# A change to a kernel

A Trainium2 kernel in raw Bass. Each change is traced through the code before it is run; then its result is given, and at the end why.

## The inputs

From the reference program:

~~~python
D_MODEL = 1024
BATCH = 1
SEQ = 256
DEPTH = 1
CHUNK = 64
LEFT_CHUNKS = 8
BAND = LEFT_CHUNKS + 1
ATTN_HEADS = 8
HEAD_DIM = 64
ATTN_WIDTH = ATTN_HEADS * HEAD_DIM
REL_MAX = 256
REL_SIZE = (CHUNK - 1) + REL_MAX + 1
SSM_WIDTH = D_MODEL // 2
SSM_GROUP = 16
SSM_GROUPS = SSM_WIDTH // SSM_GROUP
SSM_STATE = 64
DT_MIN = 0.001
DT_MAX = 0.1
N_BRANCHES = 2
IN_WIDTH = 3 * ATTN_WIDTH + SSM_WIDTH + N_BRANCHES * D_MODEL
N_EXPERTS = 32
TOP_K = 4
D_EXPERT = D_MODEL
SWIGLU_LIMIT = 7.0
SWIGLU_ALPHA = 1.702
EXPERT_BLOCK = 256
LN_EPS = 1e-5
DEEPNORM_ALPHA = (2 * DEPTH) ** 0.25
DEEPNORM_BETA = (8 * DEPTH) ** -0.25
NEG_INF = -1e30
kernel_name = "streaming_hybrid_relattn_s5_moe"
~~~

The reference program's inputs, by name, type and shape:

~~~text
x: float32 [1, 256, 1024]
ln_in_g: float32 [1024]
ln_in_b: float32 [1024]
w_in: float32 [1, 1024, 4096]
b_gate: float32 [1, 2048]
rel_bias: float32 [1, 8, 320]
lam_re: float32 [1, 32, 64]
lam_im: float32 [1, 32, 64]
log_dt: float32 [1, 32]
ssm_b_re: float32 [1, 32, 64, 16]
ssm_b_im: float32 [1, 32, 64, 16]
ssm_c_re: float32 [1, 32, 16, 64]
ssm_c_im: float32 [1, 32, 16, 64]
ssm_d: float32 [1, 512]
w_glu: float32 [1, 512, 1024]
w_up_attn: float32 [1, 512, 1024]
w_up_ssm: float32 [1, 512, 1024]
w_o: float32 [1, 1024, 1024]
ln1_g: float32 [1, 1024]
ln1_b: float32 [1, 1024]
router_w: float32 [1, 1024, 32]
router_b: float32 [1, 32]
w_gate_up: float32 [1, 32, 1024, 2048]
b_gate_up: float32 [1, 32, 2048]
w_down: float32 [1, 32, 1024, 1024]
b_down: float32 [1, 32, 1024]
ln2_g: float32 [1, 1024]
ln2_b: float32 [1, 1024]
~~~

## The kernel

This version passes the check below. Parts that the changes do not touch are left out, as marked.

~~~python
from contextlib import ExitStack
import numpy as np
import concourse.bass as bass
from concourse import mybir
F32 = mybir.dt.float32
I32 = mybir.dt.int32
U32 = mybir.dt.uint32
ALU = mybir.AluOpType
ACT = mybir.ActivationFunctionType
AX_X = mybir.AxisListType.X
P = 128
T = 256
TT = T // P
D = 1024
KD = D // P
AW = 512
KA = AW // P
HEADS, HD = 8, 64
CHUNK = 64
REL = 320
GS = 16
NST = 64
ST = 16
E = 32
# ... lines 25 to 27 left out
PAIRS = E // 2
# ... lines 29 to 33 left out
TWO_PI = 6.2831845
INV_2PI = float(1.0 / (2.0 * np.pi))
GELU_A, GELU_C = 0.044715, 0.7978845608028654
FAR = 1000.0
# ... lines 38 to 44 stand in the diff
        def sb(name, shape, dt=F32):
            return ctx.enter_context(nc.sbuf_tensor(name, shape, dt))
        def sem(name):
            return ctx.enter_context(nc.semaphore(name))
        gu_ring = sb("gu_ring", [P, 2, KD, 2 * D])
        dn_ring = sb("dn_ring", [P, KD, D])
        stream = [gu_ring[:, 0, 2 * s:2 * s + 2, :].rearrange("p a n -> p (a n)") for s in range(4)]
# ... lines 52 to 58 stand in the diff
        ct_raw = bc_raw[:, 512:1024].rearrange("p (r i c) -> p r i c", r=2, i=ST)
# ... lines 60 to 66 stand in the diff
        V = dn[:, 3072:4096].rearrange("p (a n) -> p a n", a=TT)
        relb = dn[:, 4096:6144].rearrange("p (h j) -> p h j", h=HEADS)
        CT = dn[:, 6144:7168].rearrange("p (r i c) -> p r i c", r=2, i=ST)
        uT = dn[:, 7168:8192].rearrange("p (b t) -> p b t", b=4)
# ... lines 71 to 76 left out
        s_re = wide[:, 0:1024].rearrange("p (i t) -> p i t", i=4)
# ... lines 78 to 84 stand in the diff
        sel4 = [wide[:, 1536:1792].rearrange("p (q c) -> p q c", q=4), wide[:, 1792:2048].rearrange("p (q c) -> p q c", q=4)]
        mid = sb("mid", [P, 3072])
        z_re = mid[:, 0:1024].rearrange("p (i t) -> p i t", i=4)
        z_im = mid[:, 1024:2048].rearrange("p (i t) -> p i t", i=4)
        tmp = mid[:, 2048:3072].rearrange("p (i t) -> p i t", i=4)
        S1 = mid[:, 0:2048].rearrange("p (h k) -> p h k", h=HEADS)
        S0 = mid[:, 2048:3072].rearrange("p (h k) -> p h k", h=HEADS)
        rows = mid[:, 0:2048].rearrange("p (r d) -> p r d", r=2)
        actT = mid[:, 0:512].rearrange("p (k c) -> p k c", k=4)
        ysb = mid[:, 512:1024]
# ... lines 95 to 97 left out
        bdn = mid[:, 2048:3072]
        ln2_rows = [hT_mem[:, 1024:2048], mid[:, 2048:3072]]
        attnT_m = sb("attnT", [P, 1024])
        attnT = attnT_m[:, :].rearrange("p (j t) -> p j t", j=KA)
        GTz = attnT_m[:, :].rearrange("p (a f t) -> p a f t", a=2, f=2)
        consts = sb("consts", [P, O_END])
        ident = consts[:, O_ID:O_ID + 128]
# ... lines 105 to 111 stand in the diff
        gx = sb("gx", [P, TT, ROUNDS * E])
        decay = sb("decay", [P, ST])
        turn = sb("turn", [P, ST])
# ... lines 115 to 119 left out
        psums = sb("psums", [P, 2, HEADS])
# ... lines 121 to 125 left out
        mask = sb("mask", [P, TT, E])
# ... lines 127 to 133 stand in the diff
        ones = sb("ones", [P, P])
        ps = [ctx.enter_context(nc.psum_tensor(f"ps{i}", [P, 512], F32)) for i in range(8)]
        psA, psB, psY, psM = ps[4], ps[5], ps[6], ps[7]
        x_in = [sem(f"x_in{i}") for i in range(TT)]
        const_in, cols_in, bc_in, relb_in, rb_in = (sem(n) for n in ("const_in", "cols_in", "bc_in", "relb_in", "rb_in"))
        rw_in, lnin_in, ln1_in, bgu_in, bdn_in, ln2_in = (sem(n) for n in ("rw_in", "lnin_in", "ln1_in", "bgu_in", "bdn_in", "ln2_in"))
        w_loaded = [sem(f"w_loaded{s}") for s in range(4)]
        gu_loaded = [[sem(f"gu_loaded{a}_{k}") for k in range(KD)] for a in range(2)]
        dn_loaded = [sem(f"dn_loaded{j}") for j in range(4)]
        vec_chain, act_chain, pool_chain = sem("vec_chain"), sem("act_chain"), sem("pool_chain")
        xhat_ready, hT_psum, hT_act, hT_vec = sem("xhat_ready"), sem("hT_psum"), sem("hT_act"), sem("hT_vec")
# ... lines 145 to 153 stand in the diff
        mix_ready, wo_done, h1_ready, h1T_psum, h1T_act, h1T_vec = (sem(n) for n in ("mix_ready", "wo_done", "h1_ready", "h1T_psum", "h1T_act", "h1T_vec"))
        ln1_done = sem("ln1_done")
        logit_psum, top_ready, topexp, mask_ready, pos_psum, gd_ready, gdT_psum, gdT_ready = (
            sem(n) for n in ("logit_psum", "top_ready", "topexp", "mask_ready", "pos_psum", "gd_ready", "gdT_psum", "gdT_ready"))
        gd_zero, bdn_zero = sem("gd_zero"), sem("bdn_zero")
        gdT_used, var_ready, rstd_ready = sem("gdT_used"), sem("var_ready"), sem("rstd_ready")
        slots_ready, count_ready, pad_ready = sem("slots_ready"), sem("count_ready"), sem("pad_ready")
        gtz_zero = sem("gtz_zero")
        p_ready, gather_psum, xt_ready = sem("p_ready"), sem("gather_psum"), sem("xt_ready")
        sel_ready, gu_done, gu_used, dn_used = sem("sel_ready"), sem("gu_done"), sem("gu_used"), sem("dn_used")
        pg_ready, gt_psum, gt_ready = sem("pg_ready"), sem("gt_psum"), sem("gt_ready")
# ... lines 165 to 173 stand in the diff
        blocks += [w.rearrange("(k p) n -> p k n", p=P) for w in (w_glu, w_us, w_ua)]
        blocks += [w_o[:, c:c + 512].rearrange("(k p) n -> p k n", p=P) for c in (0, 512)]
# ... lines 176 to 182 stand in the diff
        def gu_src(e, k):
# ... lines 184 to 187 left out
        @block.sync
# ... lines 189 to 195 stand in the diff
                for a in range(2):
                    ks = slice(a * nk // 2, (a + 1) * nk // 2)
                    sp.dma_start(dst[:, ks, :], src[:, ks, :]).then_inc(w_loaded[i % 4], 16)
            for tt in range(TT):
                sp.dma_start(h[:, tt, :], x[tt * P:(tt + 1) * P, :]).then_inc(x_in[tt], 16)
# ... lines 201 to 204 left out
            for a in range(2):
                sp.dma_start(relb[CHUNK * a:CHUNK * a + CHUNK, :, :],
                             bass.AP(tensor=rel_bias.tensor, offset=0, ap=[[1, CHUNK], [REL, HEADS], [1, 256]])).then_inc(relb_in, 16)
            for i in range(4, len(blocks)):
                load_block(i)
            def load_gu(e, a, k):
                sp.dma_start(gu_ring[:, a, k, :], gu_src(e, k)).then_inc(gu_loaded[a][k], 16)
# ... lines 212 to 222 stand in the diff
            sp.wait_ge(proj_done, G_END)
            load_gu(0, 0, 4)
            load_gu(0, 0, 5)
            sp.wait_ge(mix_ready, KD)
# ... lines 227 to 277 left out
        def _(act):
            chain = [0]
            def link(ins):
                chain[0] += 1
                ins.then_inc(act_chain, 1)
                act.wait_ge(act_chain, chain[0])
# ... lines 284 to 296 stand in the diff
                link(act.activation(sinT[:, b], sinT[:, b], ACT.Sin, scale=TWO_PI))
                link(act.activation(cosT[:, b], cosT[:, b], ACT.Square))
                act.activation(cosT[:, b], cosT[:, b], ACT.Copy, scale=-2.0, bias=1.0).then_inc(table_ready, 1)
            for k in (0, 1, 4, 5):
# ... lines 301 to 306 stand in the diff
                src = bank_of(g)
# ... lines 308 to 318 stand in the diff
                    a, c = divmod(g - G_V, 2)
                    ins = act.activation(V[:, a, c * 256:(c + 1) * 256], src, ACT.Copy)
# ... lines 321 to 336 left out
            for g in range(G_GATE + 4, G_GATE + 12):
# ... lines 338 to 344 stand in the diff
                a, Sx = ((0, S0), (1, S1))[i // 2]
# ... lines 346 to 354 stand in the diff
                act.activation(dst.rearrange("p h t -> p (h t)"), ps[2 + i][:, :], ACT.Copy).then_inc(pt_act, 1)
            for tt in range(TT):
                act.wait_ge(h1T_psum, 2 * tt + 2)
                act.activation(h1T[:, 4:8, tt * P:(tt + 1) * P], ps[2 * tt + 1][:, :].rearrange("p (k t) -> p k t", k=4), ACT.Copy).then_inc(h1T_act, 1)
# ... lines 359 to 365 stand in the diff
                act.activation(XT[:, 4 * i:4 * i + 4, :].rearrange("p k c -> p (k c)"), bank[:, :], ACT.Copy).then_inc(xt_ready, 1)
            def pair_work(it):
                for a in range(2):
                    n = it * 2 + a
                    act.wait_ge(xg_ready, n + 1)
                    act.activation(sig, xg, ACT.Sigmoid, scale=SWALPHA).then_inc(sig_ready, 1)
                    if a == 1:
                        act.wait_ge(gather_psum, it * 2 + 3)
                        act.activation(XT[:, 0:4, :].rearrange("p k c -> p (k c)"), psM[:, :], ACT.Copy).then_inc(xt_ready, 1)
                    act.wait_ge(gt_psum, n + 2)
                    act.activation(GTz[0:64, a, 0, :], psY[0:64, 0:256], ACT.Copy).then_inc(gt_ready, 1)
                    act.activation(GTz[64:128, a, 1, :], psY[64:128, 0:256], ACT.Copy).then_inc(gt_ready, 1)
                    act.wait_ge(at_psum, n + 1)
                    act.activation(actT[:, :, :].rearrange("p k c -> p (k c)"), psY[:, :], ACT.Copy).then_inc(at_ready, 1)
                    if a == 1:
                        act.wait_ge(gather_psum, it * 2 + 4)
                        act.activation(XT[:, 4:8, :].rearrange("p k c -> p (k c)"), psA[:, :], ACT.Copy).then_inc(xt_ready, 1)
# ... lines 383 to 393 left out
        def _(pool):
            chain = [0]
            def link(ins):
                chain[0] += 1
                ins.then_inc(pool_chain, 1)
                pool.wait_ge(pool_chain, chain[0])
            norms = [0]
            def inverse_deviation(tt):
# ... lines 402 to 408 stand in the diff
            for tt in range(TT):
                inverse_deviation(tt)
            pool.wait_ge(const_in, 16)
# ... lines 412 to 419 stand in the diff
            ci = lamw[:, 13, :].unsqueeze(2).to_broadcast([P, ST, GS])
# ... lines 421 to 432 left out
            for r in range(2):
                pool.dma_start(rows[:, r, :], lnrows_d[r:r + 1, :].to_broadcast([P, D])).then_inc(lnin_in, 16)
            pool.memset(bdn[E:2 * E, :], 0.0).then_inc(bdn_zero, 1)
            pool.memset(bdn[2 * E:P, :], 0.0).then_inc(bdn_zero, 1)
            pool.dma_start(bdn[0:E, :], bdn_d).then_inc(bdn_in, 16)
            pool.wait_ge(bdn_zero, 2)
# ... lines 439 to 456 stand in the diff
            def pair_work(it, pair):
                for a in range(2):
                    n, e = it * 2 + a, pair * 2 + a
                    pool.wait_ge(gu_done, n + 1)
                    picked = ident.rearrange("p (q e) -> p q e", q=4)[:, :, bass.ds(e, 1)].to_broadcast([P, 4, CAP])
                    pool.tensor_tensor(sel4[a], picked, ones[:, 0:CAP].unsqueeze(1).to_broadcast([P, 4, CAP]), ALU.mult).then_inc(sel_ready, 1)
            with pool.Fori(0, PAIRS) as it:
                pair_work(it, it)
            pool.wait_ge(count_ready, 1)
            fullest = pool.value_load(cint[0:1, 0:1], min_val=0, max_val=T)
            with pool.If(fullest > CAP):
                with pool.Fori(1, ROUNDS) as rnd:
# ... lines 469 to 475 left out
        def _(dve):
            chain = [0]
            def link(ins):
                chain[0] += 1
                ins.then_inc(vec_chain, 1)
                dve.wait_ge(vec_chain, chain[0])
# ... lines 482 to 554 left out
            def ssm_block(b):
                dve.wait_ge(table_ready, b + 1)
                dve.wait_ge(bu_psum, b + 1)
                cs, sn = cosT[:, b], sinT[:, b]
                for j in range(2):
                    re = ps[2 + j][:, :].rearrange("p (i t) -> p i t", i=2)
                    im = ps[4 + j][:, :].rearrange("p (i t) -> p i t", i=2)
                    v = slice(2 * j, 2 * j + 2)
                    chain[0] += 4
                    dve.tensor_tensor(z_re[:, v], re, cs[:, v], ALU.mult).then_inc(vec_chain, 1)
                    dve.tensor_tensor(tmp[:, v], im, sn[:, v], ALU.mult).then_inc(vec_chain, 1)
                    dve.tensor_tensor(z_im[:, v], im, cs[:, v], ALU.mult).then_inc(vec_chain, 1)
                    dve.wait_ge(vec_chain, chain[0] - 1)
                    dve.tensor_tensor(z_re[:, v], z_re[:, v], tmp[:, v], ALU.add).then_inc(vec_chain, 1)
                    dve.wait_ge(vec_chain, chain[0])
                    dve.tensor_tensor(tmp[:, v], re, sn[:, v], ALU.mult).then_inc(bu_used, 1)
                    dve.wait_ge(bu_used, 2 * b + j + 1)
                    link(dve.tensor_tensor(z_im[:, v], z_im[:, v], tmp[:, v], ALU.subtract))
                for zz in (z_re, z_im):
                    for i in range(4):
                        n = 4 * b + i
                        dve.tensor_tensor_scan(zz[:, i], decay[:, n:n + 1].to_broadcast([P, T]), zz[:, i], 0.0,
                                               ALU.mult, ALU.add).then_inc(vec_chain, 1)
                        chain[0] += 1
                dve.wait_ge(vec_chain, chain[0])
# ... lines 580 to 613 left out
            for a, Sx in ((1, S1), (0, S0)):
                for c in range(2):
                    nk = CHUNK * (2 * a + c + 1)
# ... lines 617 to 623 stand in the diff
                        src = src[q, :].rearrange("p (h k) -> p h k", h=hs)[:, :, 0:nk]
                        dve.tensor_tensor(Sx[q, hh, 0:nk], src, relb[q, hh, rev], ALU.add).then_inc(score_used, 1)
            dve.wait_ge(score_used, 12)
            for a, Sx in ((0, S0), (1, S1)):
                link(dve.tensor_reduce(negmax[:, a, :], Sx, AX_X, ALU.max))
# ... lines 629 to 644 stand in the diff
            for n in range(4):
                gated_ssm(n)
            for i in (0, 2, 4):
                dve.wait_ge(pt_psum, i + 1)
                dst = (PT0[:, 2 * i:2 * i + 2, :] if i < 4 else PT1[:, 4 * (i - 4):4 * (i - 4) + 4, :])
# ... lines 650 to 652 left out
            for i in range(2):
                dve.wait_ge(pv_psum, i + 1)
                dve.tensor_copy(attnT[:, 2 * i:2 * i + 2, :].rearrange("p j t -> p (j t)"), ps[2 + i][:, :]).then_inc(attn_ready, 1)
            gated_ssm(6)
            gated_ssm(7)
            for n in range(8):
                dve.wait_ge(proj_done, G_UA + n + 1)
# ... lines 660 to 666 stand in the diff
            def new_h(tt):
# ... lines 668 to 725 left out
            def pair_work(it):
                for a in range(2):
                    n = it * 2 + a
                    dve.wait_ge(gt_psum, n + 1)
                    for tt in range(TT):
                        dve.tensor_scalar(PG[:, tt, :], slots, posx[:, tt, bass.ds(n, 1)], gx[:, tt, bass.ds(n, 1)],
                                          ALU.is_equal, ALU.mult).then_inc(pg_ready, 1)
                    if a == 0:
                        dve.wait_ge(gather_psum, it * 2 + 2)
                        next_rows(it + 1)
                    dve.wait_ge(gu_done, n + 3)
                    dve.tensor_scalar(xg, psA[:, :], LIMIT, None, ALU.min).then_inc(xg_ready, 1)
                    dve.tensor_scalar(xl, psB[:, :], LIMIT, -LIMIT, ALU.min, ALU.max).then_inc(ab_free, 1)
                    dve.wait_ge(xg_ready, n + 1)
                    dve.wait_ge(ab_free, n + 2)
                    dve.scalar_tensor_tensor(out=xl, in0=xl, scalar=1.0, in1=xg, op0=ALU.add, op1=ALU.mult).then_inc(lin_ready, 1)
                    dve.wait_ge(lin_ready, n + 1)
                    dve.wait_ge(sig_ready, n + 1)
                    dve.tensor_tensor(xl, xl, sig, ALU.mult).then_inc(act_ready, 1)
                    dve.wait_ge(dn_used, n * 4 + 4)
                    dve.tensor_copy(ysb, psY[:, :]).then_inc(y_ready, 1)
# ... lines 747 to 761 left out
        def _(pe):
            pe.wait_ge(const_in, 16)
            for tt in range(TT):
                pe.wait_ge(xhat_ready, tt + 1)
                for k in range(KD):
                    c = (k % 2) * 256 + tt * P
# ... lines 768 to 781 stand in the diff
                wv = stream[blk % 4].rearrange("p (k n) -> p k n", k=KD)
# ... lines 783 to 788 left out
            def inputs_of_states(b):
                if b == 0:
                    pe.wait_ge(bt_ready, 2)
# ... lines 792 to 801 stand in the diff
                if b % 2:
                    pe.wait_ge(y_used, b)
                if b == 0:
                    pe.wait_ge(ct_ready, 1)
# ... lines 806 to 821 left out
            from_h(G_GATE + 4, 5)
            outputs_of_states(2)
# ... lines 824 to 848 stand in the diff
            for i in range(4):
# ... lines 850 to 869 left out
                    ins.then_inc(pv_psum, 1)
# ... lines 871 to 879 stand in the diff
                wo = stream[blk % 4].rearrange("p (k n) -> p k n", k=KD)
# ... lines 881 to 890 left out
            def route(tt):
                pe.wait_ge(h1T_act, tt + 1)
                pe.wait_ge(h1T_vec, tt + 1)
# ... lines 894 to 899 stand in the diff
            out_projection(1, 0)
            transpose_h1(0)
            out_projection(1, 1, range(4))
# ... lines 903 to 913 stand in the diff
            pe.matmul(ps[6][:, E:2 * E], ones[:, :], mask[:, 0, :], start=True, stop=False)
            pe.matmul(ps[6][:, E:2 * E], upper, mask[:, 1, :], start=False, stop=True)
            pe.matmul(ps[6][:, 2 * E:3 * E], ones[:, :], mask[:, 0, :], start=True, stop=False)
            pe.matmul(ps[6][:, 2 * E:3 * E], ones[:, :], mask[:, 1, :], start=False, stop=True).then_inc(pos_psum, 1)
# ... lines 918 to 924 left out
            for tt in range(TT):
                pe.transpose(psB[:, 256 + tt * P:256 + (tt + 1) * P], Gd[:, tt, :], ident).then_inc(gdT_psum, 1)
# ... lines 927 to 943 stand in the diff
                for tt in range(TT):
# ... lines 945 to 951 stand in the diff
                        pe.wait_ge(xt_ready, it * 2 + 2)
                    pe.wait_ge(ab_free, n + 1)
                    for i, k in enumerate(K_ORDER):
                        pe.wait_ge(gu_loaded[a][k], it * 16 + 16)
                        for q in range(4):
                            bank, hf = (psA, psB)[q // 2], q % 2
                            ins = pe.matmul(bank[64 * hf:64 * hf + 64, :], XT[:, k, CAP * a:CAP * a + CAP], gu_ring[:, a, k, q * 512:(q + 1) * 512],
                                            start=(i == 0), stop=False, skip_group_check=True)
                        ins.then_inc(gu_used, 1)
                    pe.wait_ge(sel_ready, n + 1)
                    for q in range(4):
# ... lines 963 to 968 stand in the diff
                    for tt in range(TT):
                        ins = pe.transpose(psY[:, tt * P:(tt + 1) * P], PG[:, tt, :], ident)
                    ins.then_inc(gt_psum, 1)
                    if a == 0:
                        pe.wait_ge(p_ready, it * 4 + 8)
                        pe.wait_ge(xt_ready, it * 2 + 2)
                        gather(0, psM)
                    pe.wait_ge(act_ready, n + 1)
                    pe.wait_ge(gt_ready, n * 2 + 2)
                    for j in range(4):
                        ins = pe.transpose(psY[:, j * P:(j + 1) * P], xl[:, j * P:(j + 1) * P], ident)
                    ins.then_inc(at_psum, 1)
                    if a == 1:
                        gather(1, psA)
                    pe.wait_ge(at_ready, n + 1)
                    for i, j in enumerate(J_ORDER):
                        pe.wait_ge(dn_loaded[j], n * 16 + 16)
                        for k in (2 * j, 2 * j + 1):
                            for hf in range(2):
                                ins = pe.matmul(psY[64 * hf:64 * hf + 64, :], actT[:, k % 4, CAP * (k // 4):CAP * (k // 4) + CAP],
                                                dn_ring[:, k, hf * 512:(hf + 1) * 512], start=(i == 0 and k % 2 == 0), stop=(i == 3 and k % 2 == 1), skip_group_check=True)
# ... lines 990 to 996 stand in the diff
                with pe.Fori(1, ROUNDS) as rnd:
# ... lines 998 to 1001 left out
def _consts():
    c = np.zeros((P, O_END), np.float32)
    c[:, O_ID:O_ID + 128] = np.eye(P)
    c[:, O_ALPHA:O_ALPHA + 128] = np.eye(P) * ALPHA
# ... lines 1006 to 1012 stand in the diff
# ... lines 1013 to 1032 left out
    ins, aps = {}, []
# ... lines 1034 to 1041 left out
~~~

## The check

Each version is built for the chip and then run in the instruction-level simulator with its race detector on. The run must end, and the outputs must be finite and agree with the reference within bounds. A version can fail by a data race, a semaphore race, a deadlock, NaN or inf, wrong values, a read of memory that it has not written, or a refusal by the build. The simulator fills memory that was never written with NaN and refuses most reads of bytes that still belong to an earlier tile.

## Change 1, to the kernel above

~~~diff
--- before.py
+++ after.py
@@ -38,7 +38,7 @@
 K_ORDER = [2, 3, 4, 5, 6, 7, 1, 0]
 J_ORDER = [1, 0, 2, 3]
 C_G, C_B, C_GATE, C_D, C_RE, C_IM, C_DT, C_END = 0, 8, 16, 32, 36, 52, 68, 84
-O_ID, O_UP, O_SLOT, O_TIME, O_MASK, O_ALPHA, O_END = 0, 128, 256, 384, 640, 648, 776
+O_ID, O_UP, O_SLOT, O_TIME, O_MASK, O_ALPHA, O_END = 0, 128, 256, 384, 640, 642, 770
 def trunk_and_moe(nc, x, w_in, w_glu, w_ua, w_us, w_o, w_gu, w_dn, rel_bias, router_w, router_b,
                   cols_d, bc_d, consts_d, lnrows_d, bgu_d, bdn_d, out):
     with ExitStack() as ctx:
@@ -52,7 +52,7 @@
         g1 = gu_ring[:, 1, :, :].rearrange("p k n -> p (k n)")
         cosT = g1[:, 0:4096].rearrange("p (b i t) -> p b i t", b=4, i=4)
         sinT = g1[:, 4096:8192].rearrange("p (b i t) -> p b i t", b=4, i=4)
-        BT = g1[:, 8192:12288].rearrange("p (r b m s) -> p r b m s", r=2, b=4, m=8)
+        BT = g1[:, 8192:9216].rearrange("p (r b m s) -> p r b m s", r=2, b=4, m=2)
         gatesT = g1[:, 12288:16384].rearrange("p (n t) -> p n t", n=16)
         bc_raw = g1[:, 12288:13312]
         bt_raw = bc_raw[:, 0:512].rearrange("p (r b s) -> p r b s", r=2, b=4)
@@ -60,7 +60,7 @@
         lamw = g1[:, 13312:13312 + 24 * ST].rearrange("p (n i) -> p n i", i=ST)
         ctw = g1[:, 14336:14336 + 1024].rearrange("p (r i c) -> p r i c", r=4, i=ST)
         dn = dn_ring[:, :, :].rearrange("p k n -> p (k n)")
-        QZ = dn[:, 0:2048].rearrange("p (h t) -> p h t", h=HEADS)
+        QT = dn[:, 0:1024].rearrange("p (j t) -> p j t", j=KA)
         KT = dn[:, 2048:3072].rearrange("p (j t) -> p j t", j=KA)
         PT0 = dn[:, 0:2048].rearrange("p (h t) -> p h t", h=HEADS)
         PT1 = dn[:, 2048:3072].rearrange("p (h t) -> p h t", h=HEADS)
@@ -78,7 +78,6 @@
         s_im = wide[:, 1024:2048].rearrange("p (i t) -> p i t", i=4)
         ssmT = wide[:, 0:1024].rearrange("p (b t) -> p b t", b=4)
         gel = wide[:, 1024:2048].rearrange("p (b t) -> p b t", b=4)
-        tmpg = [gel[:, i, :] for i in range(4)]
         h1T = wide[:, :].rearrange("p (k t) -> p k t", k=KD)
         xg, xl, sig = wide[:, 0:512], wide[:, 512:1024], wide[:, 1024:1536]
         Gd = wide[:, 0:TT * P].rearrange("p (a e) -> p a e", a=TT)
@@ -105,7 +104,7 @@
         upper = consts[:, O_UP:O_UP + 128]
         slots = consts[:, O_SLOT:O_SLOT + 128]
         times = consts[:, O_TIME:O_TIME + 256]
-        gmask = consts[:, O_MASK:O_MASK + 8]
+        gmask = consts[:, O_MASK:O_MASK + 2]
         alpha_id = consts[:, O_ALPHA:O_ALPHA + 128]
         cols = sb("cols", [P, C_END])
         posx = sb("posx", [P, TT, ROUNDS * E + 2])
@@ -127,7 +126,7 @@
         rwb = sb("rwb", [P, E])
         cmax = sb("cmax", [P, 1])
         cint = sb("cint", [P, 1], I32)
-        rw = attnT_m[:, 0:256].rearrange("p (k e) -> p k e", k=KD)
+        rw = posx[:, :, :].rearrange("p a e -> p (a e)")[:, 0:KD * E].rearrange("p (k e) -> p k e", k=KD)
         oneh = attnT_m[:, 256:512].rearrange("p (a k e) -> p a k e", a=TT, k=TOPK)
         oneg = attnT_m[:, 512:768].rearrange("p (a k e) -> p a k e", a=TT, k=TOPK)
         GdT = attnT_m[:, 768:1024]
@@ -145,9 +144,10 @@
         dt_ready, lam_ready, decay_ready, turn_ready, sin_ready, coef_ready = (
             sem(n) for n in ("dt_ready", "lam_ready", "decay_ready", "turn_ready", "sin_ready", "coef_ready"))
         ang_ready, table_ready = sem("ang_ready"), sem("table_ready")
-        qz_zero, bt_ready, ct_ready, h_ready = sem("qz_zero"), sem("bt_ready"), sem("ct_ready"), sem("h_ready")
+        bt_ready, ct_ready, h_ready = sem("bt_ready"), sem("ct_ready"), sem("h_ready")
         proj_done, proj_act, proj_vec = sem("proj_done"), sem("proj_act"), sem("proj_vec")
         bu_psum, bu_used, s_ready, y_psum, y_used = (sem(n) for n in ("bu_psum", "bu_used", "s_ready", "y_psum", "y_used"))
+        glu_psum, glu_sig, glu_ready = sem("glu_psum"), sem("glu_sig"), sem("glu_ready")
         gelu_arg, gelu_sig, gelu_ready = sem("gelu_arg"), sem("gelu_sig"), sem("gelu_ready")
         score_psum, score_used, max_ready, exp_done, p_norm = (sem(n) for n in ("score_psum", "score_used", "max_ready", "exp_done", "p_norm"))
         pt_psum, pt_act, pt_vec, pv_psum, attn_ready = (sem(n) for n in ("pt_psum", "pt_act", "pt_vec", "pv_psum", "attn_ready"))
@@ -165,9 +165,9 @@
         xg_ready, ab_free, lin_ready, sig_ready, act_ready = (sem(n) for n in ("xg_ready", "ab_free", "lin_ready", "sig_ready", "act_ready"))
         at_psum, at_ready, y_ready = sem("at_psum"), sem("at_ready"), sem("y_ready")
         combined, out_ready, out_done = sem("combined"), sem("out_ready"), sem("out_done")
-        G_U, G_Q, G_K, G_V, G_GATE, G_GLU, G_US, G_UA, G_END = 0, 4, 8, 12, 16, 32, 40, 48, 56
-        after_block = [4, 8, 12, 16, 20, 24, 28, 32, 40, 48, 56]
-        B_WO = 11
+        G_U, G_Q, G_K, G_V, G_GATE, G_US, G_UA, G_END = 0, 4, 8, 12, 16, 32, 40, 48
+        B_GLU, B_US, B_UA, B_WO = 8, 9, 10, 11
+        used_up = [(proj_done, g) for g in (4, 8, 12, 16, 20, 24, 28, 32)] + [(glu_psum, 4)]
         def w_in_block(c0):
             return w_in[:, c0:c0 + 512].rearrange("(k p) n -> p k n", p=P)
         blocks = [w_in_block(c) for c in (1536, 0, 512, 1024, 2048, 2560, 3072, 3584)]
@@ -176,7 +176,7 @@
         def bank_of(g):
             return ps[g % 2][:, 0:T]
         def read_by_act(g):
-            return g < G_GLU or (g < G_US and g % 2 == 0)
+            return g < G_US
         def group_read(g):
             mine = [i for i in range(g + 1) if read_by_act(i) == read_by_act(g)]
             return (proj_act if read_by_act(g) else proj_vec), len(mine)
@@ -189,7 +189,7 @@
         def _(sp):
             def load_block(i):
                 if i >= 4:
-                    sp.wait_ge(proj_done, after_block[i - 4])
+                    sp.wait_ge(*used_up[i - 4])
                 src = blocks[i]
                 nk = src.shape[1]
                 dst = stream[i % 4].rearrange("p (k n) -> p k n", k=nk)
@@ -212,11 +212,16 @@
             def load_dn(e, j):
                 sp.dma_start(dn_ring[:, 2 * j:2 * j + 2, :], dn_src(e, j)).then_inc(dn_loaded[j], 16)
             sp.wait_ge(pv_psum, 2)
-            sp.wait_ge(proj_done, G_US)
+            sp.wait_ge(glu_psum, 4)
             for j in J_ORDER:
                 load_dn(0, j)
-            for k in K_ORDER[0:2] + [4, 5, 0, 1]:
+            for k in K_ORDER[0:2] + [4, 5]:
                 load_gu(1, 1, k)
+            sp.wait_ge(h_ready, 1)
+            for r in range(2):
+                sp.dma_start(rows[:, r, :], lnrows_d[2 + r:3 + r, :].to_broadcast([P, D])).then_inc(ln1_in, 16)
+            load_gu(1, 1, 0)
+            load_gu(1, 1, 1)
             sp.wait_ge(proj_done, G_UA)
             load_gu(0, 0, 2)
             load_gu(0, 0, 3)
@@ -284,13 +289,11 @@
             act.dma_start(cols[:, :], cols_d).then_inc(cols_in, 16)
             act.dma_start(consts[:, :], consts_d).then_inc(const_in, 16)
             act.dma_start(rwb[:, :], router_b.to_broadcast([P, E])).then_inc(rb_in, 16)
+            act.dma_start(rw, router_w.rearrange("(k p) e -> p k e", p=P)).then_inc(rw_in, 16)
             act.wait_ge(cols_in, 16)
             act.activation(lamw[:, 0, :], cols[:, C_DT:C_DT + ST], ACT.Exp).then_inc(dt_ready, 1)
             act.wait_ge(lam_ready, 1)
             act.activation(decay[:, :], lamw[:, 1, :], ACT.Exp).then_inc(decay_ready, 1)
-            act.wait_ge(turn_ready, 1)
-            act.activation(lamw[:, 5, :], turn[:, :], ACT.Sin, scale=TWO_PI).then_inc(sin_ready, 1)
-            act.activation(lamw[:, 6, :], turn[:, :], ACT.Sin, scale=TWO_PI / 2).then_inc(sin_ready, 1)
             def tables(b):
                 act.wait_ge(ang_ready, b + 1)
                 link(act.activation(cosT[:, b], sinT[:, b], ACT.Sin, scale=TWO_PI / 2))
@@ -301,6 +304,9 @@
                 act.wait_ge(hT_psum, k // 2 + 1)
                 act.activation(hT[:, k, :], ps[4 + k // 2][:, (k % 2) * T:(k % 2) * T + T], ACT.Identity,
                                bias=cols[:, C_B + k:C_B + k + 1], scale=cols[:, C_G + k:C_G + k + 1]).then_inc(hT_act, 1)
+            act.wait_ge(turn_ready, 1)
+            act.activation(lamw[:, 5, :], turn[:, :], ACT.Sin, scale=TWO_PI).then_inc(sin_ready, 1)
+            act.activation(lamw[:, 6, :], turn[:, :], ACT.Sin, scale=TWO_PI / 2).then_inc(sin_ready, 1)
             tables(0)
             def evac(g):
                 act.wait_ge(proj_done, g + 1)
@@ -308,11 +314,7 @@
                 if g < G_Q:
                     ins = act.activation(uT[:, g - G_U, :], src, ACT.Copy)
                 elif g < G_K:
-                    j = g - G_Q
-                    if j == 0:
-                        act.wait_ge(qz_zero, 1)
-                    act.activation(QZ[0:64, 2 * j, :], src[0:64, :], ACT.Copy, scale=HD ** -0.5)
-                    ins = act.activation(QZ[64:128, 2 * j + 1, :], src[64:128, :], ACT.Copy, scale=HD ** -0.5)
+                    ins = act.activation(QT[:, g - G_Q, :], src, ACT.Copy, scale=HD ** -0.5)
                 elif g < G_V:
                     ins = act.activation(KT[:, g - G_K, :], src, ACT.Copy)
                 elif g < G_GATE:
@@ -338,7 +340,7 @@
                 evac(g)
             act.wait_ge(gelu_arg, 1)
             act.activation(gel, gel, ACT.Sigmoid, scale=2.0 * GELU_C).then_inc(gelu_sig, 1)
-            for g in range(G_GATE + 12, G_GLU):
+            for g in range(G_GATE + 12, G_US):
                 evac(g)
             act.wait_ge(max_ready, 1)
             for i in range(4):
@@ -346,9 +348,9 @@
                 for hd in range(4 * (i % 2), 4 * (i % 2) + 4):
                     act.activation(Sx[:, hd, :], Sx[:, hd, :], ACT.Exp, bias=negmax[:, a, hd:hd + 1],
                                    accum_out=psums[:, a, hd:hd + 1]).then_inc(exp_done, 1)
-                g = G_GLU + 2 * i
-                act.wait_ge(proj_done, g + 1)
-                act.activation(tmpg[i], bank_of(g), ACT.Sigmoid).then_inc(proj_act, 1)
+            for i in range(2):
+                act.wait_ge(glu_psum, i + 1)
+                act.activation(gel[:, 2 * i:2 * i + 2, :].rearrange("p b t -> p (b t)"), ps[4 + i][:, :], ACT.Sigmoid).then_inc(glu_sig, 1)
             for i in (1, 3, 5):
                 act.wait_ge(pt_psum, i + 1)
                 dst = (PT0[:, 2 * i:2 * i + 2, :] if i < 4 else PT1[:, 4 * (i - 4):4 * (i - 4) + 4, :])
@@ -359,11 +361,12 @@
                 act.wait_ge(top_ready, tt + 1)
                 act.activation(ex[:, tt, 0:TOPK], top[:, tt, 0:TOPK], ACT.Exp, bias=topf[:, tt, 7:8],
                                accum_out=ex[:, tt, 4:5]).then_inc(topexp, 1)
-            act.wait_ge(gdT_psum, 2)
+            act.wait_ge(gdT_psum, TT)
             act.activation(GdT, psB[:, 256:512], ACT.Copy).then_inc(gdT_ready, 1)
             for i, bank in ((0, psM), (1, psA)):
                 act.wait_ge(gather_psum, i + 1)
                 act.activation(XT[:, 4 * i:4 * i + 4, :].rearrange("p k c -> p (k c)"), bank[:, :], ACT.Copy).then_inc(xt_ready, 1)
+            act.wait_ge(gtz_zero, 1)
             def pair_work(it):
                 for a in range(2):
                     n = it * 2 + a
@@ -402,7 +405,6 @@
                 norms[0] += 1
                 pool.wait_ge(var_ready, norms[0])
                 pool.tensor_tensor(rstd[:, tt:tt + 1], mv[:, tt, 1:2], half_power[:, :], ALU.pow).then_inc(rstd_ready, 1)
-            pool.memset(QZ, 0.0).then_inc(qz_zero, 1)
             pool.memset(ones[:, :], 1.0).then_inc(pad_ready, 1)
             link(pool.memset(CT, 0.0))
             link(pool.memset(half_power[:, :], -0.5))
@@ -412,8 +414,8 @@
             pool.wait_ge(bc_in, 16)
             for r in range(2):
                 for b in range(4):
-                    ins = pool.tensor_tensor(BT[:, r, b], bt_raw[:, r, b].unsqueeze(1).to_broadcast([P, 8, NST]),
-                                             gmask.unsqueeze(2).to_broadcast([P, 8, NST]), ALU.mult)
+                    ins = pool.tensor_tensor(BT[:, r, b], bt_raw[:, r, b].unsqueeze(1).to_broadcast([P, 2, NST]),
+                                             gmask.unsqueeze(2).to_broadcast([P, 2, NST]), ALU.mult)
                 ins.then_inc(bt_ready, 1)
             pool.wait_ge(coef_ready, 1)
             cr = lamw[:, 12, :].unsqueeze(2).to_broadcast([P, ST, GS])
@@ -439,18 +441,13 @@
             pool.wait_ge(lnin_in, 32)
             link(pool.tensor_tensor(h[:, :, :], h[:, :, :], rows[:, 0, :].unsqueeze(1).to_broadcast([P, TT, D]), ALU.mult))
             pool.tensor_tensor(h[:, :, :], h[:, :, :], rows[:, 1, :].unsqueeze(1).to_broadcast([P, TT, D]), ALU.add).then_inc(h_ready, 1)
-            pool.wait_ge(h_ready, 1)
-            for r in range(2):
-                pool.dma_start(rows[:, r, :], lnrows_d[2 + r:3 + r, :].to_broadcast([P, D])).then_inc(ln1_in, 16)
-            pool.wait_ge(proj_done, G_END)
-            pool.dma_start(rw, router_w.rearrange("(k p) e -> p k e", p=P)).then_inc(rw_in, 16)
             for tt in range(TT):
                 inverse_deviation(tt)
             pool.wait_ge(ln1_done, TT)
             pool.wait_ge(logit_psum, TT)
             pool.memset(Gd, 0.0).then_inc(gd_zero, 1)
             pool.dma_start(bgu, bgu_d).then_inc(bgu_in, 16)
-            pool.wait_ge(gdT_used, 4)
+            pool.wait_ge(gdT_used, 1)
             pool.memset(GTz, 0.0).then_inc(gtz_zero, 1)
             for r in range(2):
                 pool.dma_start(ln2_rows[r], lnrows_d[4 + r:5 + r, :].to_broadcast([P, D])).then_inc(ln2_in, 16)
@@ -617,7 +614,7 @@
                     q = slice(64 * c, 64 * c + 64)
                     rev = slice(nk - 1, None, -1)
                     for half in range(2 * (a + 1)):
-                        dve.wait_ge(score_psum, 4 * (1 - a) + half + 1 if a else 4 + half + 1)
+                        dve.wait_ge(score_psum, half // 2 + 1 if a else 3)
                         hs = 2 if a else 4
                         hh = slice(hs * half, hs * half + hs)
                         src = ps[2 + half] if a else ps[6 + half]
@@ -629,16 +626,18 @@
             dve.tensor_scalar(negmax[:, :, :], negmax[:, :, :], -1.0, None, ALU.mult).then_inc(max_ready, 1)
             dve.wait_ge(gelu_sig, 1)
             dve.tensor_tensor(uT, uT, gel, ALU.mult).then_inc(gelu_ready, 1)
-            for i in range(4):
-                g = G_GLU + 2 * i + 1
-                dve.wait_ge(proj_done, g + 1)
-                dve.wait_ge(proj_act, G_GLU + i + 1)
-                dve.tensor_tensor(ssmT[:, i, :], bank_of(g), tmpg[i], ALU.mult).then_inc(proj_vec, 1)
+            def normalize(a, Sx):
+                dve.tensor_tensor(Sx, Sx, psums[:, a, :].unsqueeze(2).to_broadcast([P, HEADS, P * (a + 1)]), ALU.mult).then_inc(p_norm, 1)
             dve.wait_ge(exp_done, 2 * HEADS)
             link(dve.reciprocal(psums[:, :, :], psums[:, :, :]))
-            for a, Sx in ((0, S0), (1, S1)):
-                dve.tensor_tensor(Sx, Sx, psums[:, a, :].unsqueeze(2).to_broadcast([P, HEADS, P * (a + 1)]), ALU.mult).then_inc(p_norm, 1)
-            dve.wait_ge(proj_act, G_GLU + 4)
+            normalize(0, S0)
+            for i in range(2):
+                dve.wait_ge(glu_sig, i + 1)
+                dve.wait_ge(glu_psum, 2 + i + 1)
+                dve.tensor_tensor(ssmT[:, 2 * i:2 * i + 2, :].rearrange("p b t -> p (b t)"), ps[2 + i][:, :],
+                                  gel[:, 2 * i:2 * i + 2, :].rearrange("p b t -> p (b t)"), ALU.mult).then_inc(glu_ready, 1)
+            normalize(1, S1)
+            dve.wait_ge(proj_act, G_US)
             def gated_ssm(n):
                 dve.wait_ge(proj_done, G_US + n + 1)
                 dve.tensor_tensor(mixT[:, n, :], bank_of(G_US + n), gatesT[:, 8 + n, :], ALU.mult).then_inc(proj_vec, 1)
@@ -660,7 +659,7 @@
                 if n >= 2:
                     dve.wait_ge(mix_ready, n - 1)
                 dve.tensor_tensor(gel[:, n % 2, :], bank_of(G_UA + n), gatesT[:, n, :], ALU.mult).then_inc(proj_vec, 1)
-                dve.wait_ge(proj_vec, 4 + 8 + n + 1)
+                dve.wait_ge(proj_vec, 8 + n + 1)
                 dve.tensor_tensor(mixT[:, n, :], mixT[:, n, :], gel[:, n % 2, :], ALU.add).then_inc(mix_ready, 1)
             dve.wait_ge(h_ready, 1)
             dve.wait_ge(ln1_in, 32)
@@ -768,14 +767,14 @@
                     ins = pe.transpose(ps[4 + k // 2][:, c:c + P], h[:, tt, k * P:(k + 1) * P], ident)
                     if tt == TT - 1 and k % 2:
                         ins.then_inc(hT_psum, 1)
-            pe.wait_ge(hT_act, KD // 2)
-            pe.wait_ge(hT_vec, KD // 2)
             def project(g, blk, nk, lhs, rhs):
-                if g in (0, G_Q, G_K, G_V, G_GATE, G_GATE + 4, G_GATE + 8, G_GATE + 12, G_GLU, G_US, G_UA):
+                if g in (0, G_Q, G_K, G_V, G_GATE, G_GATE + 4, G_GATE + 8, G_GATE + 12, G_US, G_UA):
                     pe.wait_ge(w_loaded[blk % 4], 32 * (blk // 4 + 1))
                 if g >= 2:
                     pe.wait_ge(*group_read(g - 2))
                 for k in range(nk):
+                    if g == 0:
+                        pe.wait_ge(*((hT_act, hT_vec)[k // 2 % 2], 2 * (k // 4) + k % 2 + 1))
                     ins = pe.matmul(bank_of(g), lhs(k), rhs(k), start=(k == 0), stop=(k == nk - 1))
                 ins.then_inc(proj_done, 1)
             def from_h(g0, blk):
@@ -792,10 +791,10 @@
                     pe.wait_ge(proj_act, 4)
                 else:
                     pe.wait_ge(bu_used, 2 * b)
-                for r in range(2):
-                    for i in range(4):
-                        ins = pe.matmul(ps[2 + 2 * r + i // 2][:, (i % 2) * 256:(i % 2) * 256 + 256],
-                                        BT[:, r, b, 2 * i:2 * i + 2, :].rearrange("p m s -> p (m s)"), uT[:, b, :], start=True, stop=True)
+                for r, i in ((0, 0), (0, 2), (1, 1), (1, 3), (0, 1), (0, 3), (1, 0), (1, 2)):
+                    q = slice(32 * i, 32 * i + 32)
+                    ins = pe.matmul(ps[2 + 2 * r + i // 2][:, (i % 2) * 256:(i % 2) * 256 + 256],
+                                    BT[q, r, b].rearrange("p m s -> p (m s)"), uT[q, b, :], start=True, stop=True)
                 ins.then_inc(bu_psum, 1)
             def outputs_of_states(b):
                 pe.wait_ge(s_ready, b + 1)
@@ -824,25 +823,32 @@
             from_h(G_GATE + 8, 6)
             outputs_of_states(3)
             pe.wait_ge(bu_used, 8)
-            for half in range(4):
-                for hd in range(2 * half, 2 * half + 2):
-                    ins = pe.matmul(ps[2 + half][:, (hd % 2) * 256:(hd % 2) * 256 + 256], QZ[:, hd, P:2 * P], KT[:, hd // 2, :], start=True, stop=True)
+            def score(hd, q, nk, dst):
+                c = slice(64 * (hd % 2), 64 * (hd % 2) + 64)
+                return pe.matmul(dst, QT[c, hd // 2, q], KT[c, hd // 2, 0:nk], start=True, stop=True)
+            for two in range(2):
+                for hd in (4 * two, 4 * two + 3, 4 * two + 2, 4 * two + 1):
+                    ins = score(hd, slice(P, 2 * P), 256, ps[2 + hd // 2][:, (hd % 2) * 256:(hd % 2) * 256 + 256])
                 ins.then_inc(score_psum, 1)
             pe.wait_ge(y_used, 4)
-            for half in range(2):
-                for hd in range(4 * half, 4 * half + 4):
-                    ins = pe.matmul(ps[6 + half][:, (hd % 4) * P:(hd % 4) * P + P], QZ[:, hd, 0:P], KT[:, hd // 2, 0:P], start=True, stop=True)
-                ins.then_inc(score_psum, 1)
+            for hd in (0, 5, 4, 1, 2, 7, 6, 3):
+                ins = score(hd, slice(0, P), P, ps[6 + hd // 4][:, (hd % 4) * P:(hd % 4) * P + P])
+            ins.then_inc(score_psum, 1)
             from_h(G_GATE + 12, 7)
-            wg = stream[8 % 4].rearrange("p (k n) -> p k n", k=KA)
+            wg = stream[B_GLU % 4].rearrange("p (k n) -> p k n", k=KA)
+            pe.wait_ge(w_loaded[B_GLU % 4], 32 * (B_GLU // 4 + 1))
             pe.wait_ge(gelu_ready, 1)
-            for i in range(4):
-                for g, c in ((G_GLU + 2 * i, AW + i * P), (G_GLU + 2 * i + 1, i * P)):
-                    project(g, 8, KA, lambda k: wg[:, k, c:c + P], lambda k: uT[:, k, :])
-            wu = stream[9 % 4].rearrange("p (k n) -> p k n", k=KA)
+            for bank, c0 in ((4, AW), (2, 0)):
+                for i in range(4):
+                    for k in range(KA):
+                        ins = pe.matmul(ps[bank + i // 2][:, (i % 2) * 256:(i % 2) * 256 + 256], wg[:, k, c0 + i * P:c0 + (i + 1) * P], uT[:, k, :],
+                                        start=(k == 0), stop=(k == KA - 1), skip_group_check=True)
+                    if i % 2:
+                        ins.then_inc(glu_psum, 1)
+            wu = stream[B_US % 4].rearrange("p (k n) -> p k n", k=KA)
             def up_ssm(n):
-                project(G_US + n, 9, KA, lambda k: wu[:, k, n * P:(n + 1) * P], lambda k: ssmT[:, k, :])
-            pe.wait_ge(proj_vec, 4)
+                project(G_US + n, B_US, KA, lambda k: wu[:, k, n * P:(n + 1) * P], lambda k: ssmT[:, k, :])
+            pe.wait_ge(glu_ready, 2)
             for n in range(4):
                 up_ssm(n)
             pe.wait_ge(p_norm, 2)
@@ -871,9 +877,9 @@
             up_ssm(6)
             up_ssm(7)
             pe.wait_ge(attn_ready, 2)
-            wa = stream[10 % 4].rearrange("p (k n) -> p k n", k=KA)
+            wa = stream[B_UA % 4].rearrange("p (k n) -> p k n", k=KA)
             for n in range(8):
-                project(G_UA + n, 10, KA, lambda k: wa[:, k, n * P:(n + 1) * P], lambda k: attnT[:, k, :])
+                project(G_UA + n, B_UA, KA, lambda k: wa[:, k, n * P:(n + 1) * P], lambda k: attnT[:, k, :])
             def out_projection(tt, hf, ks=range(KD)):
                 blk = B_WO + hf
                 pe.wait_ge(w_loaded[blk % 4], 32 * (blk // 4 + 1))
@@ -894,6 +900,9 @@
                 for k in range(KD):
                     ins = pe.matmul(ps[4 + tt][:, 0:E], h1T[:, k, tt * P:(tt + 1) * P], rw[:, k, :], start=(k == 0), stop=(k == KD - 1))
                 ins.then_inc(logit_psum, 1)
+            def start_sums(tt):
+                for hf in range(2):
+                    pe.matmul(ps[2 * tt + hf][:, :], alpha_id, h[:, tt, hf * 512:(hf + 1) * 512], start=True, stop=False, skip_group_check=True)
             pe.wait_ge(mix_ready, KD)
             out_projection(0, 0)
             out_projection(0, 1)
@@ -903,11 +912,9 @@
             pe.wait_ge(rw_in, 16)
             route(0)
             out_projection(1, 1, range(4, KD))
+            start_sums(0)
             transpose_h1(1)
             route(1)
-            for tt in range(TT):
-                for hf in range(2):
-                    pe.matmul(ps[2 * tt + hf][:, :], alpha_id, h[:, tt, hf * 512:(hf + 1) * 512], start=True, stop=False, skip_group_check=True)
             pe.wait_ge(mask_ready, TT)
             pe.wait_ge(pad_ready, 1)
             pe.matmul(ps[6][:, 0:E], upper, mask[:, 0, :], start=True, stop=True)
@@ -927,17 +934,18 @@
             pe.wait_ge(p_ready, 4)
             gather(0, psM)
             gather(1, psA)
-            pe.wait_ge(gdT_ready, 1)
-            pe.wait_ge(bdn_in, 16)
-            pe.wait_ge(bdn_zero, 2)
-            for tt in range(TT):
-                for hf in range(2):
-                    pe.matmul(ps[2 * tt + hf][:, :], GdT[:, tt * P:(tt + 1) * P], bdn[:, hf * 512:(hf + 1) * 512],
-                              start=False, stop=False, skip_group_check=True).then_inc(gdT_used, 1)
+            def bias_sums():
+                pe.wait_ge(gdT_ready, 1)
+                pe.wait_ge(bdn_in, 16)
+                pe.wait_ge(bdn_zero, 2)
+                for tt in range(TT):
+                    for hf in range(2):
+                        ins = pe.matmul(ps[2 * tt + hf][:, :], GdT[:, tt * P:(tt + 1) * P], bdn[:, hf * 512:(hf + 1) * 512],
+                                        start=False, stop=False, skip_group_check=True)
+                ins.then_inc(gdT_used, 1)
             pe.sem_inc(gu_done, 2)
             pe.sem_inc(gt_psum, 1)
             pe.wait_ge(bgu_in, 16)
-            pe.wait_ge(gtz_zero, 1)
             def combine(a, n):
                 pe.wait_ge(y_ready, n + 1)
                 pe.wait_ge(gt_ready, n * 2 + 2)
@@ -945,7 +953,7 @@
                     for hf in range(2):
                         ins = pe.matmul(ps[2 * tt + hf][:, :], GTz[:, a, hf, tt * P:(tt + 1) * P], ysb, start=False, stop=False, skip_group_check=True)
                     ins.then_inc(combined, 1)
-            def pair_work(it):
+            def pair_work(it, first=False):
                 for a in range(2):
                     n = it * 2 + a
                     if a == 0:
@@ -963,6 +971,9 @@
                         bank, hf = (psA, psB)[q // 2], q % 2
                         ins = pe.matmul(bank[64 * hf:64 * hf + 64, :], sel4[a][:, q, :], bgu, start=False, stop=True, skip_group_check=True)
                     ins.then_inc(gu_done, 1)
+                    if first and a == 0:
+                        start_sums(1)
+                        bias_sums()
                     if a == 1:
                         combine(0, n - 1)
                     pe.wait_ge(pg_ready, n * 2 + 2)
@@ -990,7 +1001,8 @@
                         ins.then_inc(dn_used, 1)
                     if a == 1:
                         combine(1, n)
-            with pe.Fori(0, PAIRS) as it:
+            pair_work(0, first=True)
+            with pe.Fori(1, PAIRS) as it:
                 pair_work(it)
             fullest = pe.value_load(cint[0:1, 0:1], min_val=0, max_val=T)
             with pe.If(fullest > CAP):
@@ -1006,7 +1018,7 @@
     c[:, O_UP:O_UP + 128] = np.triu(np.ones((P, P)), 1)
     c[:, O_SLOT:O_SLOT + 128] = np.tile(np.arange(CAP), 2)[None]
     c[:, O_TIME:O_TIME + 256] = np.arange(T)[None]
-    c[np.arange(P), O_MASK + np.arange(P) // GS] = 1
+    c[np.arange(P), O_MASK + np.arange(P) // GS % 2] = 1
     return c
 def kernel(**inputs):
     import concourse.bacc as bacc
~~~

### Trace

1. The hunks in order.
 - Constants: mask columns 8 to 2, `O_ALPHA` 642, `O_END` 770.
 - `BT` goes to m=2, `QZ` becomes `QT`, `tmpg` goes, and `gmask` is two columns.
 - `rw` moves from `attnT_m` onto `posx`.
 - Semaphores: `qz_zero` goes; `glu_psum`, `glu_sig`, `glu_ready` come. The GLU groups leave `proj_done`, so `G_END` is 48. `used_up` replaces `after_block`.
 - SP takes over the ln1 row loads and reorders `load_gu`.
 - ACT issues the `rw` DMA, does the Sin work later, writes `QT`, does two wide GLU sigmoids, and waits `gtz_zero`.
 - Pool loses the `QZ` memset and two DMA jobs, and waits `gdT_used` at 1.
 - DVE gets new score waits and wide GLU multiplies.
 - PE gets 32-row state inputs, 64-row scores, GLU in banks 4, 5, 2, 3, `start_sums`, `bias_sums`, and the first pair peeled off.
 - The mask table uses `// GS % 2`.

2. Mask and `BT`. Is the two-column mask the same product? Partition p belongs to group p//16, and inside quadrant i that is 2i or 2i+1. `np.arange(P) // GS % 2` gives 0 or 1. The old `BT[:, r, b, 2*i:2*i+2]` was zero outside rows 32i to 32i+31, so the K=32 slice drops only zeros. The printed order visits banks 2, 3, 4, 5, 2, 3, 4, 5, so neighbouring row tiles never share a bank. The values agree.

3. Scores. `QT[c, hd//2]` with c = 64*(hd%2) onward matches the old zero-padded halves. Upper order 0, 3, 2, 1 uses banks 2, 3, 3, 2 and row tiles 0, 1, 0, 1. Heads 3 and 2 are neighbours from different row tiles in bank 3. The Trainium skill's PSUM page says that different row tiles may not write one bank at the same time. Head 2 shares its rows with head 0, which started just before head 3, so an overlap at the seam is possible but not established. The lower order 0, 5, 4, 1, 2, 7, 6, 3 has similar seams (5/4, 1/2, 7/6). This stays a modest risk. DVE waits: `half // 2 + 1` gives 1, 1, 2, 2 for banks 2 to 5, and 3 for banks 6 and 7, matching the three increments.

4. Stream blocks. There are 13 blocks, and i = 4 to 12 uses `used_up[0..8]`. Block 8 waits `proj_done` 20 (block 4 finished), block 11 waits 32, and block 12 waits `glu_psum` 4. GLU increments at i = 1 and 3 for each of two bank pairs, so 4 is reached. The counts resolve.

5. GLU hazards. Do banks 2 to 5 still hold unread scores? PE waits `gelu_ready` 1, which DVE raises after `dve.wait_ge(score_used, 12)`. ACT writes `gel` after `glu_psum`, itself after DVE's read of `gel`. DVE waits `glu_sig` i+1 and `glu_psum` 3, then 4. PE waits `glu_ready` 2 before `up_ssm`. `proj_act` reaches 4+4+4+4+16 = 32 = `G_US`. `proj_vec` now starts at the first US group, and `8 + n + 1` fits UA. Ordered.

6. SP loads. `uT` lies in `dn` 7168 to 8192, and its last GLU read precedes `glu_psum` 4. `rows` is overwritten after `h_ready` 1, the increment that ends Pool's reads. `load_gu(1, 1, 0)` and the next are merely later, and nothing in the trunk waits for them.

7. `rw` on `posx`. With four rounds, `posx` has 2*130 = 260 columns, and `rw` takes flat 0 to 255, which includes the tt=0 pad columns 128 and 129. Whether a pad write lands before `route(1)` is decided in omitted lines; no conclusion is drawn.

8. First pair. Which Pool work now sits behind PE's `gdT_used`? Before, PE ran the four bias matmuls, each incrementing `gdT_used`, ahead of the pair loop. Now `bias_sums()` is only defined there, and its single call is in `pair_work(0, first=True)`, after `ins.then_inc(gu_done, 1)` of a = 0.

9. PE's path to that call, n = 0. It waits for `xt_ready`, `ab_free` and `gu_loaded[0][k]`, and then, ahead of the bias matmuls with `sel4[0]`:
 `pe.wait_ge(sel_ready, n + 1)`, which needs `sel_ready` >= 1. Only then come `gu_done`, `start_sums(1)`, `bias_sums()` and the increment `ins.then_inc(gdT_used, 1)`.

10. Pool's path to `sel_ready`. In program order: `pool.dma_start(bgu, bgu_d)`, `pool.wait_ge(gdT_used, 1)`, `pool.memset(GTz, 0.0)`, the two `ln2_rows` DMAs, the definition of `pair_work`, then `with pool.Fori(0, PAIRS)`. Inside, `pool.wait_ge(gu_done, n + 1)` is met at once for n = 0 through `pe.sem_inc(gu_done, 2)`, and the `tensor_tensor` raises `sel_ready` to 1. That instruction is behind the `gdT_used` wait in Pool's own stream.

11. Can anything else break the circle? The hunk covers old lines 439 to 456 and the listing continues at `def pair_work`, so no earlier selector write fits there. PE pre-increments only `gu_done` and `gt_psum` in the printed lines. Pool's increments for n = 0 and 1 yield exactly 1 and 2, the values PE waits for, so a hidden pre-increment of `sel_ready` would let PE read `sel4` before it is written. `gdT_used` has one printed increment, in `bias_sums`. So PE waits for Pool at `sel_ready` 1 and Pool waits for PE at `gdT_used` 1, both at 0.

12. The other moved wait. ACT waits `gtz_zero` before `pair_work`, which also depends on Pool's memset and stalls in turn. Its order alone would be sound, since `combine` waits `gt_ready`, which ACT raises after `gtz_zero`.

13. Weighing. The circle PE `sel_ready` -> Pool `gdT_used` -> PE is independent of timing and is met in the first expert's first pass on every schedule. The row-tile seams in the scores and the unseen `posx` pad write come earlier but are only possible. The forecast is that the run stops with PE and Pool waiting on each other, before any expert is combined.

Verdict before the run: it deadlocks (chance of passing: 3 in 100).

### Result

The version failed with a data race.

~~~text
PsumBankConflict: PSUM bank conflict (core 0): PE WRITE(ps2) and the earlier PE WRITE(ps2) both use PSUM bank 2, partitions 0-31, and nothing orders them: the earlier instruction is PE instruction #49 and engine PE is only synchronized with PE instructions through #48. PSUM collision: two Tensor Engine matmuls from different row tiles (stationary operands at SBUF partitions 0 and 32, tiling mode 32x128) write the same PSUM bank quadrant (partitions 0-127 and 0-127) without ordering. The PE array runs different row tiles of one tiling mode concurrently; on trn2 this is NRT error 1004 (PSUM_COLLISION) at 4 or more fp32 columns per matmul and silently wrong sums at 1-2 columns.
Prior Instruction I-1973 :  PE Matmult wait:S[proj_act]>=4 out=[dt.float32@ps2_set:[[512, 128], [1, 256]]] in=[dt.float32@dn_ring_set+7168:[[8192, 32], [1, 256]], dt.float32@gu_ring_set+24576:[[32768, 32], [1, 128]]] start_tensor_calc=True stop_tensor_calc=True tile_size=(32, 128) tile_position=(0, 0) 
Current Instruction I-1977 :  PE Matmult out=[dt.float32@ps2_set+256:[[512, 128], [1, 256]]] in=[dt.float32@dn_ring_set+269312:[[8192, 32], [1, 256]], dt.float32@gu_ring_set+1073152:[[32768, 32], [1, 128]]] start_tensor_calc=True stop_tensor_calc=True tile_size=(32, 128) tile_position=(32, 0) 
~~~

## Trying a fix

The message sets two `ps2` writes of `inputs_of_states(0)` side by side: I-1973 at row tile 0, columns from 0, and I-1977 at row tile 32, columns from 256. In the loop order they are (0, 0) and (0, 1), four instructions apart. The new slice `BT[q, r, b]` made them different row tiles, and distance or disjoint columns give no order. All four banks repeat this. So do the scores: even and odd heads, rows 0 and 64, share banks 2 to 7. A repair needs a PE completion wait between row tiles of one bank; placed once per batch it keeps the narrow operands and every reader's layout. Steps 9 to 11 hold as well: `sel_ready` and `gdT_used` form a circle, so the sums must precede the `sel_ready` wait.

~~~diff
--- before.py
+++ after.py
@@ -149,4 +149,5 @@
         bu_psum, bu_used, s_ready, y_psum, y_used = (sem(n) for n in ("bu_psum", "bu_used", "s_ready", "y_psum", "y_used"))
         glu_psum, glu_sig, glu_ready = sem("glu_psum"), sem("glu_sig"), sem("glu_ready")
+        row_tiles_done = sem("row_tiles_done")
         gelu_arg, gelu_sig, gelu_ready = sem("gelu_arg"), sem("gelu_sig"), sem("gelu_ready")
         score_psum, score_used, max_ready, exp_done, p_norm = (sem(n) for n in ("score_psum", "score_used", "max_ready", "exp_done", "p_norm"))
@@ -786,4 +787,9 @@
                     else:
                         project(g0 + j, blk, KD, lambda k: wv[:, k, j * P:(j + 1) * P], lambda k: hT[:, k, :])
+            row_batches = [0]
+            def finish_row_tiles(ins):
+                row_batches[0] += 1
+                ins.then_inc(row_tiles_done, 1)
+                pe.wait_ge(row_tiles_done, row_batches[0])
             def inputs_of_states(b):
                 if b == 0:
@@ -793,4 +799,6 @@
                     pe.wait_ge(bu_used, 2 * b)
                 for r, i in ((0, 0), (0, 2), (1, 1), (1, 3), (0, 1), (0, 3), (1, 0), (1, 2)):
+                    if (r, i) == (0, 1):
+                        finish_row_tiles(ins)
                     q = slice(32 * i, 32 * i + 32)
                     ins = pe.matmul(ps[2 + 2 * r + i // 2][:, (i % 2) * 256:(i % 2) * 256 + 256],
@@ -827,10 +835,14 @@
                 c = slice(64 * (hd % 2), 64 * (hd % 2) + 64)
                 return pe.matmul(dst, QT[c, hd // 2, q], KT[c, hd // 2, 0:nk], start=True, stop=True)
-            for two in range(2):
-                for hd in (4 * two, 4 * two + 3, 4 * two + 2, 4 * two + 1):
-                    ins = score(hd, slice(P, 2 * P), 256, ps[2 + hd // 2][:, (hd % 2) * 256:(hd % 2) * 256 + 256])
-                ins.then_inc(score_psum, 1)
+            for hd in (0, 2, 4, 6, 1, 3, 5, 7):
+                if hd == 1:
+                    finish_row_tiles(ins)
+                ins = score(hd, slice(P, 2 * P), 256, ps[2 + hd // 2][:, (hd % 2) * 256:(hd % 2) * 256 + 256])
+                if hd in (3, 7):
+                    ins.then_inc(score_psum, 1)
             pe.wait_ge(y_used, 4)
-            for hd in (0, 5, 4, 1, 2, 7, 6, 3):
+            for hd in (0, 2, 4, 6, 1, 3, 5, 7):
+                if hd == 1:
+                    finish_row_tiles(ins)
                 ins = score(hd, slice(0, P), P, ps[6 + hd // 4][:, (hd % 4) * P:(hd % 4) * P + P])
             ins.then_inc(score_psum, 1)
@@ -967,4 +979,7 @@
                                             start=(i == 0), stop=False, skip_group_check=True)
                         ins.then_inc(gu_used, 1)
+                    if first and a == 0:
+                        start_sums(1)
+                        bias_sums()
                     pe.wait_ge(sel_ready, n + 1)
                     for q in range(4):
@@ -972,7 +987,4 @@
                         ins = pe.matmul(bank[64 * hf:64 * hf + 64, :], sel4[a][:, q, :], bgu, start=False, stop=True, skip_group_check=True)
                     ins.then_inc(gu_done, 1)
-                    if first and a == 0:
-                        start_sums(1)
-                        bias_sums()
                     if a == 1:
                         combine(0, n - 1)
~~~

Each batch now holds one row tile per bank, and PE waits for its last matmul before another row tile enters. Six increments meet six waits. `score_psum` still reaches 1 after heads 0 to 3, then 2 and 3. The bias sums need only `gdT_ready`, `bdn_in` and `bdn_zero`, none of which waits for a selector, so Pool can pass `gdT_used`. Unseen lines around `posx` and `rw` remain the chief risk, with other first-pair overlaps never yet reached. Chance of passing: 76 in 100.

The patched version passed the check.

The run confirms that the waits satisfy the race detector and that the run ends with right values; it was not made on a chip. The patch cures the fault, giving up overlap between row-tile batches. "A repair needs a PE completion wait" is too strong: one bank per row tile, with DVE's reads changed to match, needs none. Nor is it true that "the sums must precede" the selector wait: Pool could write its first selectors before waiting for `gdT_used`. Neither hunk ran alone.

## Why change 1 failed

The deciding rule is in both the message and the Trainium skill's PSUM page: different row tiles may not access one bank at the same time, and software must order them. Before the change, zero-padded `BT` and `QZ` kept all 128 rows in use, so there was only one row tile.

Harm on a chip is unclear. The three matmuls in between, and row tile 32 being busy with (1,1), may separate the pair. The skill gives pc-ordered completion, which does not by itself show that this spacing suffices. The scores of change 1 had less spacing: heads 3 and 2 wrote bank 3 from different row tiles with no matmul in between.

The trace in hindsight. Step 2 went wrong. It listed banks 2, 3, 4, 5, 2, 3, 4, 5 and concluded that "neighbouring row tiles never share a bank". It took a distance of four matmuls for order, while the rule asks for synchronization, not spacing.

Step 3 quoted that very rule for the scores, then left it as a "modest risk". It looked only at adjacent seams, although heads 0 and 1 also share bank 2 from different row tiles. Step 13 ranked the score seams below the deadlock as "only possible", though no printed line orders them, and it left out the state inputs of step 2, which come earlier still in PE's stream. Its forecast that the run stops in the deadlock was therefore wrong.

The circle of steps 8 to 11 follows from the printed lines but was not run, because the race stopped the run first. The patched version does not have it: `bias_sums()` now precedes PE's wait for `sel_ready`.

To carry over. When a change cuts matmul operands to 32 or 64 rows at differing start partitions, list the row tile and bank of every matmul. Any bank written from two row tiles of one tiling mode in the same group of 32 partitions needs a real wait between the writes, on the first write's completion or on a reader that waited for it, or an explicit drain of PE, however many matmuls lie between them and whichever columns they use.
